# A change to a kernel

A Trainium2 kernel in Tile for eight cores. Each change is traced through the code before it is run; then its result is given, and at the end why.

## The reference

~~~python
import math
import jax, jax.numpy as jnp
from jax import lax
import numpy as np
D_MODEL = 1024
BATCH = 1
SEQ = 1024
DEPTH = 1
CHUNK = 64
Q_BLOCK = 128
MIX_WIDTH = D_MODEL
HG_WIDTH = MIX_WIDTH // 2
HG_HEADS = 4
HG_DK = HG_WIDTH // HG_HEADS
FOX_WIDTH = MIX_WIDTH - HG_WIDTH
FOX_HEADS = 8
FOX_DH = FOX_WIDTH // FOX_HEADS
IN_COLS = 4 * HG_WIDTH + 3 * FOX_WIDTH + FOX_HEADS
N_EXPERT_GROUPS = 4
EXPERTS_PER_GROUP = 4
N_EXPERTS = N_EXPERT_GROUPS * EXPERTS_PER_GROUP
TOP_K = 2
EXPERT_HIDDEN = D_MODEL // 2
NORM_EPS = 1e-6
NEG_INF = -1e30
kernel_name = "hybrid_hgrn2_fox_hiermoe_block"
def rms_norm(x, gain):
    xf = x.astype(jnp.float32)
    y = xf * lax.rsqrt(jnp.mean(xf * xf, axis=-1, keepdims=True) + NORM_EPS)
    return (y * gain.astype(jnp.float32)).astype(x.dtype)
def hgrn2_mixer(q_raw, f_raw, i_raw, g_raw, lower_bound, norm_gain):
    B, S, _ = q_raw.shape
    nc = S // CHUNK
    f32 = jnp.float32
    q = jax.nn.silu(q_raw.astype(f32))
    lb = lower_bound.astype(f32)
    f = lb + (1.0 - lb) * jax.nn.sigmoid(f_raw.astype(f32))
    log_f = jnp.log(f)
    k = 1.0 - f
    v = i_raw.astype(f32)
    def to_chunks(t):
        return t.reshape(B, nc, CHUNK, HG_HEADS, HG_DK).transpose(1, 0, 3, 2, 4)
    causal = jnp.tril(jnp.ones((CHUNK, CHUNK), dtype=bool))
    def step(state, inp):
        qc, kc, vc, lfc = inp
        b = jnp.cumsum(lfc, axis=2)
        o_inter = jnp.einsum('bhtk,bhkv->bhtv', qc * jnp.exp(b), state)
        diff = b[:, :, :, None, :] - b[:, :, None, :, :]
        decay = jnp.where(causal[:, :, None], jnp.exp(jnp.minimum(diff, 0.0)), 0.0)
        scores = jnp.einsum('bhtk,bhtsk,bhsk->bhts', qc, decay, kc)
        o_intra = jnp.einsum('bhts,bhsv->bhtv', scores, vc)
        b_last = b[:, :, -1:, :]
        new_state = (jnp.exp(b_last[:, :, 0, :])[..., None] * state
                     + jnp.einsum('bhsk,bhsv->bhkv', kc * jnp.exp(b_last - b), vc))
        return new_state, o_inter + o_intra
    s0 = jnp.zeros((B, HG_HEADS, HG_DK, HG_DK), f32)
    _, o = lax.scan(step, s0, (to_chunks(q), to_chunks(k), to_chunks(v), to_chunks(log_f)))
    o = o.transpose(1, 0, 3, 2, 4).reshape(B, S, HG_HEADS, HG_DK)
    o = rms_norm(o, norm_gain)
    o = o.reshape(B, S, HG_WIDTH) * jax.nn.silu(g_raw.astype(f32))
    return o.astype(q_raw.dtype)
def fox_mixer(q_raw, k_raw, v_raw, f_raw, f_bias, norm_gain):
    B, S, _ = q_raw.shape
    f32 = jnp.float32
    def heads(t):
        return t.astype(f32).reshape(B, S, FOX_HEADS, FOX_DH).transpose(0, 2, 1, 3)
    q = heads(q_raw) * (FOX_DH ** -0.5)
    k = heads(k_raw)
    v = heads(v_raw)
    log_f = jax.nn.log_sigmoid(f_raw.astype(f32) + f_bias.astype(f32))
    cum = jnp.cumsum(log_f, axis=1).transpose(0, 2, 1)
    key_pos = jnp.arange(S)
    def block(i):
        start = i * Q_BLOCK
        qb = lax.dynamic_slice_in_dim(q, start, Q_BLOCK, axis=2)
        cb = lax.dynamic_slice_in_dim(cum, start, Q_BLOCK, axis=2)
        logits = jnp.einsum('bhtd,bhsd->bhts', qb, k) + (cb[..., :, None] - cum[..., None, :])
        mask = (start + jnp.arange(Q_BLOCK))[:, None] >= key_pos[None, :]
        logits = jnp.where(mask, logits, NEG_INF)
        p = jax.nn.softmax(logits, axis=-1)
        return jnp.einsum('bhts,bhsd->bhtd', p, v)
    o = lax.map(block, jnp.arange(S // Q_BLOCK))
    o = o.transpose(1, 0, 3, 2, 4).reshape(B, S, FOX_HEADS, FOX_DH)
    o = rms_norm(o, norm_gain)
    return o.reshape(B, S, FOX_WIDTH).astype(q_raw.dtype)
def hier_moe(x, w_group, b_group, w_expert, b_expert, w_gate, w_up, w_down):
    B, S, D = x.shape
    t = x.reshape(-1, D)
    pg = jax.nn.softmax((t @ w_group + b_group).astype(jnp.float32), axis=-1)
    gsel = jnp.argmax(pg, axis=-1)
    pg_sel = jnp.max(pg, axis=-1)
    e_logits = (t @ w_expert + b_expert).astype(jnp.float32).reshape(-1, N_EXPERT_GROUPS, EXPERTS_PER_GROUP)
    e_logits = jnp.take_along_axis(e_logits, gsel[:, None, None], axis=1)[:, 0]
    pe = jax.nn.softmax(e_logits, axis=-1)
    top_p, top_i = lax.top_k(pe, TOP_K)
    top_p = top_p / jnp.sum(top_p, axis=-1, keepdims=True)
    expert_id = gsel[:, None] * EXPERTS_PER_GROUP + top_i
    weights = pg_sel[:, None] * top_p
    gates = jnp.sum(jax.nn.one_hot(expert_id, N_EXPERTS, dtype=jnp.float32) * weights[..., None], axis=1)
    gates = gates.astype(t.dtype)
    y = jnp.zeros_like(t)
    for e in range(N_EXPERTS):
        h = jax.nn.silu(t @ w_gate[e]) * (t @ w_up[e])
        y = y + gates[:, e:e + 1] * (h @ w_down[e])
    return y.reshape(B, S, D)
def setup_float32(seed: int = 0) -> dict:
    key = jax.random.key(0)
    ks = jax.random.split(key, 20)
    f32 = jnp.float32
    L, D = DEPTH, D_MODEL
    nrm = lambda k, shape, scale: jax.random.normal(k, shape, f32) * scale
    return {
        "x": jax.random.normal(ks[0], (BATCH, SEQ, D), f32),
        "attn_norm": 1.0 + nrm(ks[1], (L, D), 0.02),
        "w_in": nrm(ks[2], (L, D, IN_COLS), D ** -0.5),
        "hg_lb_logits": nrm(ks[3], (L + 1, HG_WIDTH), 0.5),
        "hg_norm": 1.0 + nrm(ks[4], (L, HG_DK), 0.02),
        "fox_f_bias": nrm(ks[5], (L, FOX_HEADS), 0.1),
        "fox_norm": 1.0 + nrm(ks[6], (L, FOX_DH), 0.02),
        "w_out": nrm(ks[7], (L, MIX_WIDTH, D), MIX_WIDTH ** -0.5),
        "ffn_norm": 1.0 + nrm(ks[8], (L, D), 0.02),
        "w_group": nrm(ks[9], (L, D, N_EXPERT_GROUPS), D ** -0.5),
        "b_group": nrm(ks[10], (L, N_EXPERT_GROUPS), 0.01),
        "w_expert": nrm(ks[11], (L, D, N_EXPERTS), D ** -0.5),
        "b_expert": nrm(ks[12], (L, N_EXPERTS), 0.01),
        "w_gate": nrm(ks[13], (L, N_EXPERTS, D, EXPERT_HIDDEN), D ** -0.5),
        "w_up": nrm(ks[14], (L, N_EXPERTS, D, EXPERT_HIDDEN), D ** -0.5),
        "w_down": nrm(ks[15], (L, N_EXPERTS, EXPERT_HIDDEN, D), EXPERT_HIDDEN ** -0.5),
        "final_norm": 1.0 + nrm(ks[16], (D,), 0.02),
    }
def reference_float32(x, attn_norm, w_in, hg_lb_logits, hg_norm, fox_f_bias, fox_norm, w_out, ffn_norm,
              w_group, b_group, w_expert, b_expert, w_gate, w_up, w_down, final_norm):
    lb_all = jnp.cumsum(jax.nn.softmax(hg_lb_logits.astype(jnp.float32), axis=0), axis=0)
    o0 = 0
    o1 = o0 + HG_WIDTH
    o2 = o1 + HG_WIDTH
    o3 = o2 + HG_WIDTH
    o4 = o3 + HG_WIDTH
    o5 = o4 + FOX_WIDTH
    o6 = o5 + FOX_WIDTH
    o7 = o6 + FOX_WIDTH
    h = x
    for l in range(DEPTH):
        xn = rms_norm(h, attn_norm[l])
        u = xn @ w_in[l]
        o_a = hgrn2_mixer(u[..., o0:o1], u[..., o1:o2], u[..., o2:o3], u[..., o3:o4],
                          lb_all[l], hg_norm[l])
        o_b = fox_mixer(u[..., o4:o5], u[..., o5:o6], u[..., o6:o7], u[..., o7:IN_COLS],
                        fox_f_bias[l], fox_norm[l])
        h = h + jnp.concatenate([o_a, o_b], axis=-1) @ w_out[l]
        h = h + hier_moe(rms_norm(h, ffn_norm[l]), w_group[l], b_group[l], w_expert[l], b_expert[l],
                         w_gate[l], w_up[l], w_down[l])
    return rms_norm(h, final_norm)
_drawn_inputs = setup_float32
def setup_float32(seed=0):
    import zlib
    import numpy as np
    out = dict(_drawn_inputs(seed))
    spreads = {}
    factors = {'hg_norm': 4.222,
     'fox_norm': 2.777,
     'ffn_norm': 2.704,
     'b_group': 4.358,
     'b_expert': 7.284,
     'final_norm': 2.861}
    for name, (base, spread) in spreads.items():
        noise = np.random.default_rng([zlib.crc32(name.encode()), seed]).standard_normal(out[name].shape)
        drawn = base * np.exp(spread * noise) if base else spread * noise
        out[name] = __import__('jax').numpy.asarray(drawn.astype(out[name].dtype))
    for name, factor in factors.items():
        out[name] = (out[name] * factor).astype(out[name].dtype)
    return out
def setup_inputs():
    return {k: jnp.asarray(v).astype(jnp.bfloat16) for k, v in setup_float32(0).items()}
def reference(**inputs):
    out = reference_float32(**{k: v.astype(jnp.float32) for k, v in inputs.items()})
    return jax.tree.map(lambda v: v.astype(jnp.bfloat16), out)
~~~

## The kernel

This version passes the check below. Parts that the changes do not touch are left out, as marked.

~~~python
import concourse.bass as bass
from concourse import mybir
from concourse.libnrt import CoreAddress
from concourse.replica_groups import get_dma_mask_from_physical, logical_to_physical_core_id
from concourse.kernels.custom_comms.mesh import tile_mesh_allgather_device, tile_mesh_alltoall_device
AX = ("core_a", "core_b", "hbm")
BF = mybir.dt.bfloat16
F16 = mybir.dt.float16
F32 = mybir.dt.float32
U32 = mybir.dt.uint32
I32 = mybir.dt.int32
U8 = mybir.dt.uint8
ACTF = mybir.ActivationFunctionType
ALU = mybir.AluOpType
AXL = mybir.AxisListType
EPS = 1e-6
CAP = 256
ECAP = 168
WIN = ((0, ECAP), (CAP - ECAP, CAP))
PCAP = 48
def input_shard_spec():
    return {
        "x": (None, AX, None),
    }
def kernel(tc, ins, outs):
    nc = tc.nc
    V, A, T, P_, S_ = nc.vector, nc.scalar, nc.tensor, nc.gpsimd, nc.sync
    G = [list(range(8))]
# ... lines 29 to 34 left out
    DI, DC, DR = mybir.DependencyInfo, mybir.DependencyClass, mybir.DependencyReason
    def after(inst, earlier, cls=DC.Sync):
        tc.add_manual_dep(inst.ins, earlier.ins.name, DI(cls, DR.DATA), reason="order")
    def queued(inst, earlier):
        after(inst, earlier, DC.NoSync)
    EXPLN = "natural_log_exp_and_others"
    pre0 = A.preload_act_table_set(EXPLN)
    perm_cm = tc.sbuf_pool(name="perm", bufs=1)
    perm = perm_cm.__enter__()
# ... lines 44 to 46 left out
    mix = mix_cm.__enter__()
    ET = mybir.EngineType
    sched = tc.manual_schedule(engines={ET.PE, ET.DVE, ET.Activation, ET.SP})
    sched.__enter__()
    def ps(shape=(128, 512), dt=F32):
        return psum.tile(list(shape), dt, name="ps", tag="A", bufs=8)
    def warm(rhs, n):
        pw = ps()
        for _ in range(n):
            T.matmul(pw[:, 0:rhs.shape[-1]], rhs[:, 0:128], rhs, start=True, stop=True)
    x_own = perm.tile([128, 1024], BF, name="x_own")
    S_.dma_start(out=x_own[:], in_=ins["x"][0])
    ag8 = mix.tile([128, 8], BF, name="ag8")
    lbl = perm.tile([128, 2], BF, name="lbl")
    whg = [mix.tile([128, 8, 128], BF, name="whg%d" % j) for j in range(2)]
    wvg = mix.tile([128, 8, 256], BF, name="wvg")
    wqk = mix.tile([128, 8, 128], BF, name="wqk")
    wvf = mix.tile([128, 8, 65], BF, name="wvf")
    fbias = perm.tile([128, 1], BF, name="fbias")
    ogain = perm.tile([128, 8], BF, name="ogain")
    fg8 = perm.tile([128, 8], BF, name="fg8")
    wo = perm.tile([128, 8, 1024], BF, name="wo")
    wr = perm.tile([128, 8, 24], BF, name="wr")
    rbias = perm.tile([128, 24], BF, name="rbias")
    ngain = perm.tile([128, 1024], BF, name="ngain")
    wg = perm.tile([128, 2, 8, 512], BF, name="wg")
    wu = perm.tile([128, 2, 8, 512], BF, name="wu")
    wd = perm.tile([128, 2, 4, 1024], BF, name="wd")
    def wcol(off, n):
        return w_in[:, ds(off, n)].rearrange("(a p) c -> p a c", p=128)
    with nc.allow_non_contiguous_dma(reason="per-channel vectors and column slices"):
        A.dma_start(out=ag8[:], in_=ins["attn_norm"][0].rearrange("(a p) -> p a", p=128))
        A.dma_start(out=lbl[:], in_=ins["hg_lb_logits"][:, ds(head * 128, 128)].rearrange("l p -> p l"))
# ... lines 80 to 96 left out
    NROW = 8 * PCAP + CAP
    PC = ((0, 512), (512, 256), (768, 256))
    yb = [nc.dram_tensor("yb%d" % n, (NROW, w), F16) for n, (c0, w) in enumerate(PC)]
    zrow = perm.tile([128, 512], F16, name="zrow")
    V.memset(zrow[:], 0.0)
    for n, (c0, w) in enumerate(PC):
# ... lines 103 to 106 left out
        with nc.allow_non_contiguous_dma(reason="per-channel vectors and column slices"):
# ... lines 108 to 130 left out
    ones_f = perm.tile([128, 512], F32, name="ones_f")
    P_.memset(ones_f[:], 1.0)
    eps_t = perm.tile([128, 1], F32, name="eps_t")
    P_.memset(eps_t[:], EPS)
    ident32 = perm.tile([128, 128], F32, name="ident32")
    P_.affine_select(out=ident32[:], in_=ones_f[:, 0:128], pattern=[[-1, 128]], compare_op=ALU.is_equal, fill=0.0,
                     base=0, channel_multiplier=1)
    ident = perm.tile([128, 128], F16, name="ident")
    V.tensor_copy(ident[:], ident32[:])
    warm(zrow[:], 8)
    xss = mix.tile([128, 2], F32, name="xss")
    xjk = mix.tile([128, 2, 512], F32, name="xjk", tag="t4")
    queued(A.activation(xjk[:, 0, :], x_own[:, 0:512], ACTF.Square, accum_out=xss[:, 0:1]), pre0)
    V.scalar_tensor_tensor(xjk[:, 1, :], x_own[:, 512:1024], 1.0, x_own[:, 512:1024], ALU.mult, ALU.mult, accum_out=xss[:, 1:2])
    xrs = mix.tile([128, 1], F32, name="xrs")
    xb = mix.tile([128, 1], F32, name="xb")
# ... lines 147 to 149 left out
    xn = mix.tile([128, 1024], F16, name="xn")
    xTs = [mix.tile([128, 4, 128], F16, name="xTs%d" % c) for c in range(2)]
    xTg = [mix.tile([128, 8, 4, 128], F16, name="xTg%d" % c) for c in range(2)]
    agf = mix.tile([128, 8], F32, name="agf")
    V.tensor_copy(agf[:], ag8[:])
    fbf = mix.tile([128, 1], F32, name="fbf")
# ... lines 156 to 163 left out
    with tc.collective(replica_groups=G, shared_outs=[xTg[0][:], xTg[1][:]], sems=2) as cc:
        incs = [cc.remote_dma_broadcast_einops(xTg[c][:], xTs[c][:], remote_sem=cc.sems[c], repeat="R p k f -> S p R k f")
                for c in range(2)]
        trig0 = cc.triggers[0]
        for c in range(2):
            cc.wait_inc(cc.sems[c], incs[c], acquire=[xTg[c][:]])
    later_loads(trig0)
    warm(zrow[:], 5)
    identb = perm.tile([128, 128], BF, name="identb")
    V.tensor_copy(identb[:], ident32[:])
    xTo = perm.tile([128, 8, 128], BF, name="xTo")
# ... lines 175 to 178 left out
    lb = perm.tile([128, 1], F32, name="lb")
    oml = perm.tile([128, 1], F32, name="oml")
    dl = perm.tile([128, 1], F32, name="dl")
    V.tensor_sub(dl[:], lbl[:, 1:2], lbl[:, 0:1])
    V.tensor_scalar(dl[:], dl[:], 85.0, None, ALU.min)
    el_ = perm.tile([128, 1], F32, name="el_")
# ... lines 185 to 189 left out
    zero32 = perm.tile([128, 128], F32, name="zero32")
    P_.memset(zero32[:], 0.0)
    mask_ts = perm.tile([128, 128], BF, name="mask_ts")
    P_.affine_select(out=mask_ts[:], in_=zero32[:], pattern=[[-1, 128]], compare_op=ALU.is_ge, fill=-1e30, base=0,
                     channel_multiplier=1)
    mask_st = perm.tile([128, 128], BF, name="mask_st")
    P_.affine_select(out=mask_st[:], in_=zero32[:], pattern=[[1, 128]], compare_op=ALU.is_ge, fill=-1e30, base=0,
                     channel_multiplier=-1)
    tri_incl = perm.tile([128, 128], F32, name="tri_incl")
    P_.affine_select(out=tri_incl[:], in_=ones_f[:, 0:128], pattern=[[1, 128]], compare_op=ALU.is_ge, fill=0.0, base=0,
                     channel_multiplier=-1)
    tri_strict = perm.tile([128, 128], F16, name="tri_strict")
    V.tensor_sub(tri_strict[:], tri_incl[:], ident32[:])
    ones16 = perm.tile([128, 128], F16, name="ones16")
    V.tensor_copy(ones16[:], ones_f[:, 0:128])
    Qa = mix.tile([128, 1024], F16, name="Qa")
    Ka = mix.tile([128, 1024], F16, name="Ka")
# ... lines 207 to 211 left out
    Va = mix.tile([128, 8, 65], F16, name="Va")
    P_.memset(Va[:, :, 64:65], 1.0)
    par = perm.tile([128, 8], F32, name="par")
    P_.iota(par[:], pattern=[[0, 4], [1, 2]], base=0, channel_multiplier=0, allow_small_or_imprecise_dtypes=True)
    def level_mask(nm, w):
        m = perm.tile([128, 128], F32, name="lm32_" + nm)
        cur = perm.tile([128, 128], F32, name="lmc_" + nm)
        B = 2 * w if nm != "base" else 8
# ... lines 220 to 231 left out
        m8 = perm.tile([128, 4, 128], U8, name="lm8_" + nm)
# ... lines 233 to 235 left out
    St = mix.tile([128, 4, 128], F16, name="St")
    P_.memset(St[:], 0.0)
    io4 = perm.tile([128, 16], F32, name="io4")
    P_.iota(io4[:], pattern=[[1, 16]], base=0, channel_multiplier=0, allow_small_or_imprecise_dtypes=True)
    meta = perm.tile([128, 8, 6], F16, name="meta")
    P_.iota(meta[:, :, 0], pattern=[[128, 8]], base=0, channel_multiplier=1, allow_small_or_imprecise_dtypes=True)
    P_.memset(meta[:, :, 1], 1.0)
    blk = perm.tile([128, 8], F32, name="blk")
    P_.iota(blk[:], pattern=[[PCAP, 8]], base=0, channel_multiplier=0, allow_small_or_imprecise_dtypes=True)
    seg = perm.tile([128, 24], F16, name="seg")
    base16 = perm.tile([128, 24], F16, name="base16")
    neg16 = perm.tile([128, 128], F16, name="neg16")
# ... lines 248 to 254 left out
    ioc = perm.tile([128, CAP], F16, name="ioc")
    P_.iota(ioc[:], pattern=[[1, CAP]], base=1, channel_multiplier=0, allow_small_or_imprecise_dtypes=True)
    cst = perm.tile([128, 3, 8, 16], F16, name="cst")
    P_.iota(cst[:], pattern=[[1, 3], [0, 8], [3, 16]], base=1, channel_multiplier=0, allow_small_or_imprecise_dtypes=True)
    trash = perm.tile([128, 2], F32, name="trash")
    P_.iota(trash[:], pattern=[[128, 2]], base=8 * PCAP, channel_multiplier=1, allow_small_or_imprecise_dtypes=True)
    lgt = perm.tile([128, 24], F32, name="lgt")
    P_.memset(rbias[:, 4:8], -3e38)
    P_.memset(wr[:, :, 4:8], 0.0)
    def xt(k, r0, n):
        return xTg[k // 4][:, r0:r0 + n, k % 4, :]
# ... lines 266 to 271 left out
    def proj_q(j, c):
        if c == 0:
            pq[j] = ps()
        xh = xTg[c][:, ds(half * 4, 4), :, :]
        for k in range(4):
            T.matmul(pq[j][:], whg[j][:, c * 4 + k, :], xh[:, :, k, :], start=(c == 0 and k == 0), stop=(c == 1 and k == 3))
    def proj_qk(cb, c):
        if c == 0:
            pqk[cb] = ps()
        for k in range(c * 4, c * 4 + 4):
            T.matmul(pqk[cb][:], wqk[:, k, :], xt(k, cb * 4, 4), start=(k == 0), stop=(k == 7))
    def proj_v(c):
        pv[c] = ps((128, 4, 65))
        for t in range(4):
            for k in range(8):
                T.matmul(pv[c][:, t, :], xTg[k // 4][:, c * 4 + t, k % 4, :], wvf[:, k, :], start=(k == 0), stop=(k == 7))
    def vg_mm(t):
        if t % 2 == 0:
            pvg[t // 2] = ps((128, 2, 256))
        for k in range(8):
            T.matmul(pvg[t // 2][:, t % 2, :], xTg[k // 4][:, ds(half * 4 + t, 1), k % 4, :].rearrange("p a f -> p (a f)"),
                     wvg[:, k, :], start=(k == 0), stop=(k == 7))
    V.tensor_copy(fbf[:], fbias[:])
    e2 = mix.tile([128, 2, 512], F32, name="e2", tag="t4")
    sg = mix.tile([128, 512], F32, name="sg")
    lf = mix.tile([128, 512], F32, name="lf")
    b = mix.tile([128, 512], F32, name="b")
    k16 = mix.tile([128, 512], F16, name="k16")
    q16 = mix.tile([128, 512], F16, name="q16")
    z = mix.tile([128, 8], F32, name="z")
    az = mix.tile([128, 8], F32, name="az")
    lg = mix.tile([128, 8], F32, name="lg")
    inc = mix.tile([128, 8], F32, name="inc")
    hl = mix.tile([128, 8, 2], F16, name="hl")
    ncum = mix.tile([128, 8], F32, name="ncum")
    vg = mix.tile([128, 4, 256], F16, name="vg")
    mx2 = mix.tile([128, 2, 8], F32, name="mx2")
    nm16 = mix.tile([128, 8], F16, name="nm16")
    PT = mix.tile([128, 36, 128], F16, name="PT")
    lsum = mix.tile([128, 8], F32, name="lsum")
    fss = mix.tile([128, 8], F32, name="fss")
    fsq = mix.tile([128, 8, 64], F32, name="fsq")
    osf = perm.tile([128, 8, 64], F16, name="osf")
    b4 = b[:].rearrange("p (a c) -> p a c", c=128)
    bst = mix.tile([128, 4], F32, name="bst")
    dd = mix.tile([128, 2, 4, 128], F32, name="dd")
    ee = mix.tile([128, 2, 512], F16, name="ee")
    kk = mix.tile([128, 512], F16, name="kk")
    qq = mix.tile([128, 512], F16, name="qq")
    dec = mix.tile([128, 4], F32, name="dec")
    dec0 = mix.tile([128, 4], F32, name="dec0")
    kt = mix.tile([128, 512], F16, name="kt")
    sl_ = mix.tile([128, 4, 128], F32, name="sl_")
    send16 = mix.tile([128, 128], F16, name="send16")
    ev = mix.tile([128, 8, 128], F16, name="ev")
    qb, kb = lf, sg
    qb16 = mix.tile([128, 512], BF, name="qb16")
    kb16 = mix.tile([128, 512], BF, name="kb16")
    gx = mix.tile([128, 4, 128], F32, name="gx")
    sin = mix.tile([128, 128], F32, name="sin")
    sf = mix.tile([128, 4, 128], F16, name="sf")
    hss = mix.tile([128, 4], F32, name="hss")
    hsq = mix.tile([128, 128], F32, name="hsq")
    osh = perm.tile([128, 8, 128], F16, name="osh")
    orh = perm.tile([128, 8, 128], F16, name="orh")
    orf = perm.tile([128, 8, 64], F16, name="orf")
# ... lines 338 to 341 left out
    def fox_max_mm(j, i):
        n = (j + 1) * 128
        c0, c1 = i * 512, min(n, i * 512 + 512)
        last = c1 == n
        pl = pl_[j, i] = ps()
        T.matmul(pl[:, 0:c1 - c0], Qa[0:66, j * 128:n], Ka[0:66, c0:c1], start=True, stop=not last)
        if last:
            T.matmul(pl[:, j * 128 - c0:n - c0], identb[:], mask_ts[:], start=False, stop=True)
    def fox_max_red(j, i):
        n = min((j + 1) * 128 - i * 512, 512)
        V.reduce_max(mx2[:, i, j:j + 1], pl_[j, i][:, 0:n], axis=AXL.X)
    def fox_row_mm(c):
        pm = pm_[c] = ps()
        for j in range(4):
            T.matmul(pm[96:97, j * 128:(j + 1) * 128], nm16[:, c * 4 + j:c * 4 + j + 1], ident[:], start=True, stop=True)
    def fox_exp_mm(j, i0):
        n, i1 = (j + 1) * 128, min(j + 1, i0 + 4)
        pl = pl_["x", j, i0] = ps((128, 4, 128))
        for i in range(i0, i1):
            T.matmul(pl[:, i - i0, :], Ka[0:97, i * 128:(i + 1) * 128], Qa[0:97, j * 128:n], start=True, stop=i < j)
            if i == j:
                T.matmul(pl[:, i - i0, :], identb[:], mask_st[:], start=False, stop=True)
    def fox_exp_act(j, i0):
        o, i1 = j * (j + 1) // 2, min(j + 1, i0 + 4)
        A.activation(PT[:, o + i0:o + i1, :], pl_["x", j, i0][:, 0:i1 - i0, :], ACTF.Exp)
    def fox_pv(j):
        o = j * (j + 1) // 2
        c, t = j // 4, j % 4
        if t == 0:
            pf_[c] = ps((128, 4, 65))
        for i in range(j + 1):
            T.matmul(pf_[c][:, t, :], PT[:, o + i, :], Va[:, i, :], start=(i == 0), stop=(i == j))
    lev = {}
    def lev_d(w, eng=V):
        nb = 512 // (2 * w)
        bb = b[:].rearrange("p (n w) -> p n w", w=2 * w)
        d = e2[:, 1, :] if w == 64 else mix.tile([128, 512], F32, name="d", tag="d", bufs=3)[:]
        dv = d.rearrange("p (n w) -> p n w", w=2 * w)
        ref = bb[:, :, w - 1:w].broadcast_to((128, nb, w))
        lev[w] = d
        return [eng.tensor_sub(dv[:, :, 0:w], ref, bb[:, :, 0:w]), eng.tensor_sub(dv[:, :, w:2 * w], bb[:, :, w:2 * w], ref)]
    def lev_ex(w):
        ex = mix.tile([128, 512], F16, name="ex", tag="ex", bufs=4)
        A.activation(ex[:], lev[w], ACTF.Exp)
        lev[w] = ex
    def lev_qk(w):
        q_v = q16[:].rearrange("p (n w) -> p n w", w=2 * w)
        k_v = k16[:].rearrange("p (n w) -> p n w", w=2 * w)
        qk = mix.tile([128, 512], F16, name="qk", tag="qk", bufs=4)
        qv = qk[:].rearrange("p (n w) -> p n w", w=2 * w)
        ev_ = lev[w][:].rearrange("p (n w) -> p n w", w=2 * w)
        V.tensor_mul(qv[:, :, 0:w], ev_[:, :, 0:w], k_v[:, :, 0:w])
        V.tensor_mul(qv[:, :, w:2 * w], ev_[:, :, w:2 * w], q_v[:, :, w:2 * w])
        lev[w] = qk
    def lev_mm(w):
        qk = lev[w]
        pS = ps((128, 4, 128))
        for j in range(4):
            T.matmul(pS[:, j, :], qk[:, j * 128:(j + 1) * 128], qk[:, j * 128:(j + 1) * 128], start=True, stop=True)
        lev[w] = pS
    def lev_st(w):
        pS = lev[w]
        if w == 64:
            A.copy(St[0:64, :, 64:128], pS[0:64, :, 64:128])
        elif w == 32:
            A.copy(St[0:32, :, 32:64], pS[0:32, :, 32:64])
            A.copy(St[64:96, :, 96:128], pS[64:96, :, 96:128])
        else:
            V.copy_predicated(St[:], masks["base" if w == 4 else str(w)][:], pS[:])
    pool_last = []
    def pool_chain(insts):
        for i_ in insts if isinstance(insts, list) else [insts]:
            if pool_last:
                queued(i_, pool_last.pop())
            pool_last.append(i_)
    b8 = b[:].rearrange("p (n w) -> p n w", w=8)
    d8 = mix.tile([128, 512], F32, name="d8")
    prev = (pid + 7) % 8
    flag = perm.tile([128, 1], F32, name="flag")
# ... lines 421 to 558 left out
    fox_max_red(1, 0)
    A.activation(gx[:], gx[:], ACTF.Ln, bias=1.0)
    fox_exp_mm(7, 0)
    fox_exp_mm(5, 0)
# ... lines 563 to 565 left out
    fox_exp_mm(4, 0)
    A.activation(gx[:], gx[:], ACTF.Exp, scale=-1.0)
    lev_st(16)
    fox_exp_act(4, 4)
# ... lines 570 to 573 left out
    V.tensor_scalar(nm16[:, 0:4], mx2[:, 0, 0:4], -1.0 / 64.0, None, ALU.mult)
    tile_mesh_allgather_device(tc, ev[:], send16[:], "R p f -> S p R f", replica_groups=G)
    fox_exp_mm(6, 0)
    fox_exp_act(4, 0)
# ... lines 578 to 598 left out
    for j in range(4):
        A.activation(hsq[:], po[:, j, :], ACTF.Square, accum_out=hss[:, j:j + 1])
    fox_pv(6)
    fox_exp_act(2, 0)
    fox_pv(7)
    A.activation(hss[:], hss[:], ACTF.Ln, bias=eps_t[:], scale=1.0 / 128.0)
    V.tensor_copy(lsum[:, 4:8], pf_[1][:, :, 64])
    A.activation(hss[:], hss[:], ACTF.Exp, scale=-0.5)
    fox_exp_mm(3, 0)
    V.scalar_tensor_tensor(lsum[:, 4:8], lsum[:, 4:8], EPS, lsum[:, 4:8], ALU.mult, ALU.mult)
    fox_exp_act(1, 0)
    fox_exp_act(0, 0)
# ... lines 611 to 613 left out
    fox_pv(2)
    A.activation(fsq[:, 4:8, :], pf_[1][:, :, 0:64], ACTF.Square)
    fox_pv(3)
    for j in range(4):
        V.scalar_tensor_tensor(osh[:, ds(half * 4 + j, 1), :].rearrange("p a f -> p (a f)"), po[:, j, :], hss[:, j:j + 1],
                               gx[:, j, :], ALU.mult, ALU.mult)
    V.reduce_sum(fss[:, 4:8], fsq[:, 4:8, :], axis=AXL.X)
    A.activation(fsq[:, 0:4, :], pf_[0][:, :, 0:64], ACTF.Square)
    V.tensor_copy(lsum[:, 0:4], pf_[0][:, :, 64])
    V.scalar_tensor_tensor(fss[:, 4:8], fss[:, 4:8], 1.0 / 64.0, lsum[:, 4:8], ALU.mult, ALU.add)
    V.scalar_tensor_tensor(lsum[:, 0:4], lsum[:, 0:4], EPS, lsum[:, 0:4], ALU.mult, ALU.mult)
    A.activation(fss[:, 4:8], fss[:, 4:8], ACTF.Ln)
    V.reduce_sum(fss[:, 0:4], fsq[:, 0:4, :], axis=AXL.X)
    A.activation(fss[:, 4:8], fss[:, 4:8], ACTF.Exp, scale=-0.5)
    V.scalar_tensor_tensor(fss[:, 0:4], fss[:, 0:4], 1.0 / 64.0, lsum[:, 0:4], ALU.mult, ALU.add)
    A.activation(fss[:, 0:4], fss[:, 0:4], ACTF.Ln)
    V.tensor_mul(osf[:, 4:8, :], pf_[1][:, :, 0:64], fss[:, 4:8].rearrange("p (a c) -> p a c", c=1).broadcast_to((128, 4, 64)))
    A.activation(fss[:, 0:4], fss[:, 0:4], ACTF.Exp, scale=-0.5)
    V.tensor_mul(osf[:, 0:4, :], pf_[0][:, :, 0:64], fss[:, 0:4].rearrange("p (a c) -> p a c", c=1).broadcast_to((128, 4, 64)))
    pwr = ps()
    for k in range(6):
        T.matmul(pwr[:], zrow[:, 0:128], zrow[:], start=True, stop=True)
    wr16 = perm.tile([128, 8, 24], F16, name="wr16")
    P_.tensor_mul(wr16[:], wr[:], fg8[:].rearrange("p (k a) -> p k a", a=1).broadcast_to((128, 8, 24)))
    woT = perm.tile([128, 8, 128], BF, name="woT")
    pwo = ps((128, 8, 128), BF)
    for k in range(8):
        T.transpose(pwo[:, k, :], wo[:, ds(pid, 1), k * 128:(k + 1) * 128].rearrange("p a f -> p (a f)"), identb[:])
    A.copy(woT[:], pwo[:])
    HC = ((0, 512), (512, 768), (768, 1024))
    phs = [ps((128, c1 - c0)) for c0, c1 in HC]
    for m, (c0, c1) in enumerate(HC):
        T.matmul(phs[m][:], identb[:], x_own[:, c0:c1], start=True, stop=False)
    for k in range(8):
        T.matmul(pwr[:, 0:24], woT[:, k, :], wr16[:, k, :], start=(k == 0), stop=(k == 7))
    wor = perm.tile([128, 24], F16, name="wor")
    wora = perm.tile([128, 8, 24], F16, name="wora")
    with tc.collective(replica_groups=G, shared_outs=[orh[:], orf[:], wora[:]], sems=3) as cc:
        i0 = cc.remote_dma_broadcast_einops(orh[:], osh[:], remote_sem=cc.sems[0], rearrange="R P S F -> S P R F")
        i1 = cc.remote_dma_broadcast_einops(orf[:], osf[:], remote_sem=cc.sems[1], rearrange="R P S F -> S P R F")
        cc.wait_inc(cc.sems[0], i0, acquire=[orh[:]])
        oc = perm.tile([128, 1024], F16, name="oc")
        oT = [perm.tile([128, 2, 128], F16, name="oT%d" % k) for k in range(4)]
        ogf = perm.tile([128, 2], F32, name="ogf")
        V.tensor_copy(ogf[:, 0:1], ogain[:, 0:1])
        V.tensor_copy(ogf[:, 1:2], ogain[:, 4:5])
        V.tensor_copy(oc[:, 0:512].rearrange("p (h f) -> p h f", f=128),
                      orh[:].rearrange("p (h s) f -> p h s f", s=2)[:, :, ds(quad, 1), :].rearrange("p h s f -> p h (s f)"))
        V.tensor_copy(wor[:], pwr[:, 0:24])
        i2 = cc.remote_dma_broadcast_einops(wora[:], wor[:], remote_sem=cc.sems[2], repeat="R p f -> S p R f")
        cc.wait_inc(cc.sems[1], i1, acquire=[orf[:]])
        cc.wait_inc(cc.sems[2], i2, acquire=[wora[:]])
    pts = [ps((128, 2, 128), F16), ps((128, 2, 128), F16)]
    for k in range(4):
        T.transpose(pts[k // 2][:, k % 2, :], oc[:, k * 128:(k + 1) * 128], ident[:])
    A.mul(oT[0][:], pts[0][:], ogf[:, 0:1])
    V.tensor_scalar(oT[1][:], pts[1][:], ogf[:, 0:1], None, ALU.mult)
    def out_mm(m, k0):
        for k in range(k0, k0 + 4):
            T.matmul(phs[m][:], oT[k // 2][:, k % 2, :], wo[:, k, slice(*HC[m])], start=False, stop=(k == 7))
    out_mm(0, 0)
    for k in range(4):
        T.transpose(pts[k // 2][:, k % 2, :], orf[:, 2 * k:2 * k + 2, :].rearrange("p a f -> p (a f)"), ident[:])
    A.mul(oT[2][:], pts[0][:], ogf[:, 1:2])
    V.tensor_scalar(oT[3][:], pts[1][:], ogf[:, 1:2], None, ALU.mult)
    out_mm(1, 0)
    out_mm(2, 0)
    mix_cm.__exit__(None, None, None)
    moe_cm = tc.sbuf_pool(name="moe", bufs=1)
    moe = moe_cm.__enter__()
    h = perm.tile([128, 1024], F32, name="h")
    h16 = perm.tile([128, 1024], F16, name="h16")
    hs2 = perm.tile([128, 3], F32, name="hs2")
    hb = perm.tile([128, 1], F32, name="hb")
    junk = perm.tile([128, 512], F32, name="junk")
    td = nc.dram_tensor("td", (1024, 1024), F16)
    fgf = perm.tile([128, 8], F32, name="fgf")
    V.tensor_copy(fgf[:], fg8[:])
    with tc.collective(replica_groups=G, shared_outs=[td[:, :]], sems=2) as cc:
        incs = []
        for n in range(2):
            sl = slice(n * 512, (n + 1) * 512)
            for m in ((0,), (1, 2))[n]:
                out_mm(m, 4)
                A.activation(junk[:, 0:HC[m][1] - HC[m][0]], phs[m][:], ACTF.Square, accum_out=hs2[:, m:m + 1])
                V.tensor_copy(h16[:, slice(*HC[m])], phs[m][:])
                if m == 0:
                    V.tensor_scalar(hb[:], hs2[:, 0:1], 1.0 / 1024.0, EPS, ALU.mult, ALU.add)
            incs.append(cc.remote_dma_broadcast_einops(td[:, sl].rearrange("(r p) f -> p r f", p=128), h16[:, sl],
                                                       remote_sem=cc.sems[n], repeat="R p f -> S p R f"))
        tdtrig = cc.triggers[1]
        tc.declare_no_dep(tdtrig.ins, cc.triggers[0].ins, reason="columns")
        for n in range(2):
            cc.wait_inc(cc.sems[n], incs[n], acquire=[td[:, n * 512:(n + 1) * 512]])
    plg = ps((128, 24))
    for k in range(8):
        T.matmul(plg[:], xTo[:, k, :], wr16[:, k, :], start=(k == 0), stop=False)
    for k in range(8):
        T.matmul(plg[:], oT[k // 2][:, k % 2, :], wora[:, k, :], start=False, stop=(k == 7))
    V.scalar_tensor_tensor(hb[:], hs2[:, 1:2], 1.0 / 1024.0, hb[:], ALU.mult, ALU.add)
    rec = perm.tile([128, 17], F32, name="rec")
    gates = rec[:, 0:16]
    rs = rec[:, 16:17]
    rs_ = perm.tile([128, 1], F32, name="rs_")
    A.activation(rs_[:], hs2[:, 2:3], ACTF.Ln, bias=hb[:], scale=1.0 / 1024.0)
    A.activation(rs, rs_[:], ACTF.Exp, scale=-0.5)
    warm(zrow[:], 20)
    V.scalar_tensor_tensor(lgt[:], plg[:], rs, rbias[:], ALU.mult, ALU.add)
    g8 = perm.tile([128, 8], F32, name="g8")
    gi = perm.tile([128, 8], U32, name="gi")
    V.max(g8[:], lgt[:, 0:8])
    ngm = perm.tile([128, 1], F32, name="ngm")
    V.tensor_scalar(ngm[:], g8[:, 0:1], -1.0, None, ALU.mult)
    gex = perm.tile([128, 4], F32, name="gex")
    gsum = perm.tile([128, 1], F32, name="gsum")
    A.activation(gex[:], lgt[:, 0:4], ACTF.Exp, bias=ngm[:], accum_out=gsum[:])
    V.max_index(gi[:], g8[:], lgt[:, 0:8])
    gif = perm.tile([128, 1], F32, name="gif")
    V.tensor_copy(gif[:], gi[:, 0:1])
    pen = perm.tile([128, 4], F32, name="pen")
    V.tensor_scalar(pen[:], io4[:, 0:4], gif[:], -1e30, ALU.not_equal, ALU.mult)
    es = perm.tile([128, 4, 4], F32, name="es")
    V.tensor_add(es[:], lgt[:, 8:24].rearrange("p (g e) -> p g e", e=4),
                 pen[:].rearrange("p (g e) -> p g e", e=1).broadcast_to((128, 4, 4)))
    e8 = perm.tile([128, 8], F32, name="e8")
    ei = perm.tile([128, 8], U32, name="ei")
    V.max(e8[:], es[:].rearrange("p g e -> p (g e)"))
    de = perm.tile([128, 1], F32, name="de")
# ... lines 742 to 744 left out
    eif = perm.tile([128, 2], F32, name="eif")
    V.tensor_copy(eif[:], ei[:, 0:2])
    den = perm.tile([128, 1], F32, name="den")
    V.scalar_tensor_tensor(den[:], de[:], 1.0, gsum[:], ALU.add, ALU.mult)
    wts = perm.tile([128, 2], F32, name="wts")
    V.reciprocal(wts[:, 0:1], den[:])
    V.tensor_mul(wts[:, 1:2], wts[:, 0:1], de[:])
    gt2 = perm.tile([128, 16], F32, name="gt2")
# ... lines 753 to 755 left out
    gall = perm.tile([128, 8, 17], F32, name="gall")
    with tc.collective(replica_groups=G, shared_outs=[gall[:]], sems=1, stream="g") as cc:
        i0 = cc.remote_dma_broadcast_einops(gall[:], rec[:], remote_sem=cc.sems[0], repeat="R p f -> S p R f")
        queued(cc.triggers[0], tdtrig)
        cc.wait_inc(cc.sems[0], i0, acquire=[gall[:]])
    for m in range(3):
        queued(V.tensor_copy(h[:, slice(*HC[m])], phs[m][:]), gdone)
    gm = gall[:, :, ds(pid * 2, 2)]
    used = perm.tile([128, 2, 8], F16, name="used")
    V.tensor_scalar(used[:].rearrange("p e b -> p b e"), gm, 0.0, None, ALU.is_gt)
    m3 = perm.tile([128, 3, 8], F16, name="m3")
# ... lines 767 to 769 left out
    exi = perm.tile([128, 24], F16, name="exi")
    V.tensor_tensor_scan(exi[:], seg[:], m3f, 0.0, ALU.mult, ALU.add)
    ex16 = perm.tile([128, 24], F16, name="ex16")
    V.tensor_sub(ex16[:], exi[:], m3f)
    um16 = perm.tile([128, 8], F16, name="um16")
# ... lines 775 to 783 left out
    mid = perm.tile([128, 1], F32, name="mid")
    V.tensor_scalar(mid[:], pp[:, 32:33], float(CAP - ECAP), None, ALU.max)
    z3 = perm.tile([128, 3, 8], F32, name="z3")
    V.tensor_mul(z3[:, 0:2], pp[:, 0:16].rearrange("p (c b) -> p c b", b=8), m3[:, 0:2])
    V.scalar_tensor_tensor(z3[:, 2], pp[:, 16:24], mid[:], m3[:, 2], ALU.add, ALU.mult)
    posm = perm.tile([128, 8], F32, name="posm")
    V.tensor_add(posm[:], z3[:, 0], z3[:, 1])
    V.tensor_add(posm[:], posm[:], z3[:, 2])
    Pm = perm.tile([128, 8, CAP], F16, name="Pm")
    gidx = perm.tile([128, 2], I32, name="gidx")
    xr = moe.tile([128, 2, 1024], F16, name="xr")
    pti = [ps((128, 1)), ps((128, 1))]
    def place(eng, t):
        return eng.tensor_scalar(Pm[:, t, :], ioc[:], posm[:, t:t + 1], None, ALU.is_equal)
    def gather(st):
        V.tensor_copy(gidx[:, st:st + 1], pti[st][:])
        return P_.indirect_dma_start(out=xr[:, st, :], out_offset=None, in_=td[:, :],
                                     in_offset=bass.IndirectOffsetOnAxis(ap=gidx[:, st:st + 1], axis=0))
    poolp = place(P_, 7)
    m23 = P_.tensor_copy(meta[:, :, 2:4], gm)
    m5 = P_.tensor_copy(meta[:, :, 5], gall[:, :, 16])
    queued(m23, poolp)
    queued(m5, m23)
    for t in range(7):
        place(V, t)
    for i, t in enumerate((0, 1, 2, 3, 4, 7, 5, 6)):
        if i == 3:
            warm(zrow[:], 1)
# ... lines 812 to 814 left out
    dr = perm.tile([128, 8], F32, name="dr")
    V.tensor_scalar(dr[:], pp[:, 24:32], float(PCAP), 8.0 * PCAP, ALU.is_ge, ALU.mult)
    dr1 = perm.tile([128, 8], F32, name="dr1")
    V.tensor_add(dr1[:], pp[:, 24:32], blk[:])
    gat0 = gather(0)
    queued(gat0, m5)
    gat1 = gather(1)
    queued(gat1, gat0)
    V.tensor_tensor(meta[:, :, 4], dr1[:], dr[:], ALU.max)
    for o, src in chunks[12:]:
        after(S_.dma_start(out=o, in_=src), gat1)
# ... lines 826 to 830 left out
    gs = moe.tile([128, 2, 6], F32, name="gs")
    V.tensor_copy(gs[:], pi[:])
    dg = moe.tile([128, 2, 128], F16, name="dg")
    for st in range(2):
        V.tensor_scalar(dg[:, st, :], ident[:], gs[:, st, 5:6], None, ALU.mult)
    sidx = moe.tile([128, 2], I32, name="sidx")
    tmp2 = moe.tile([128, 2], F32, name="tmp2")
# ... lines 838 to 840 left out
    pre1 = A.preload_act_table_set("silu_and_others")
    queued(pre1, de_exp)
    xg = moe.tile([128, 8, CAP], F16, name="xg")
    fgb = fgf[:].rearrange("p (k a) -> p k a", a=1)
# ... lines 845 to 852 left out
    ue16 = moe.tile([128, 9, 16], F16, name="ue16")
# ... lines 854 to 856 left out
    ua16 = moe.tile([128, 9, 8], F16, name="ua16")
    uev = ue16[:].rearrange("p b (c e) -> p b c e", e=2)
    V.tensor_max(ua16[:], uev[:, :, :, 0], uev[:, :, :, 1])
    hT = moe.tile([128, 2, 4, CAP], F16, name="hT")
    V.memset(hT[:, 0, :, ECAP:CAP], 0.0)
    V.memset(hT[:, 1, :, 0:CAP - ECAP], 0.0)
    def arrive_rows():
        po_ = moe.tile([128, 8], F32, name="po_")
        ppo = ps((128, 8))
        T.matmul(ppo[:], tri_strict[:], ua16[:, 8, :], start=True, stop=True)
        V.scalar_tensor_tensor(po_[:], ppo[:], 1.0, ua16[:, 8, :], ALU.add, ALU.mult)
        V.tensor_scalar(po_[:], po_[:], fit[:], None, ALU.mult)
        SelT = moe.tile([128, 3, 8, 16], F16, name="SelT")
        for j in range(3):
            V.tensor_tensor(SelT[:, j], cst[:, j], po_[:].rearrange("p (c a) -> p c a", a=1).broadcast_to((128, 8, 16)), ALU.is_equal)
        return SelT
    Sel = moe.tile([128, 3, 128], F16, name="Sel")
    def arrive_sel(SelT):
        psl = ps((128, 3, 128), F16)
        for j in range(3):
            T.transpose(psl[:, j, :], SelT[:, j].rearrange("p c a -> p (c a)"), ident[:])
        V.tensor_copy(Sel[:], psl[:])
    for e in range(2):
        for m in range(4):
            if e == 0 and m == 2:
# ... lines 882 to 884 left out
                cnt = moe.tile([128, 40], F32, name="cnt")
# ... lines 886 to 894 left out
                big = moe.tile([128, 1], F32, name="big")
                V.reduce_max(big[:], cnt[:], axis=AXL.X)
                over = moe.tile([128, 1], I32, name="over")
                V.tensor_scalar(over[:], big[:], 0.0, None, ALU.is_gt)
                fit = moe.tile([128, 1], F32, name="fit")
# ... lines 900 to 911 left out
            sgm = moe.tile([128, ECAP], F32, name="sgm", bufs=2)
            lsilu = A.activation(sgm[:], pg_[:], ACTF.Silu)
            V.tensor_mul(hT[:, e, m, slice(*WIN[e])], sgm[:], pu_[:])
        if e == 0:
            rv = nc.values_load(over[0:1, 0:1], min_val=0, max_val=1)
            with tc.If(rv > 0) as branch:
                tF = moe.tile([128, 8, 128], F16, name="tF")
# ... lines 919 to 922 left out
                wgf = moe.tile([128, 8, 512], BF, name="wgf")
                wuf = moe.tile([128, 8, 512], BF, name="wuf")
                wdf = moe.tile([128, 4, 1024], BF, name="wdf")
                with tc.For_i(0, 16, 1) as e:
# ... lines 927 to 935 left out
                    sf_ = moe.tile([128, 512], F32, name="sf_")
                    A.activation(sf_[:], pg_[:], ACTF.Silu, scale=rs)
                    hF = moe.tile([128, 512], F16, name="hF")
# ... lines 939 to 942 left out
                    hFT = moe.tile([128, 4, 128], F16, name="hFT")
# ... lines 944 to 952 left out
    yrecv = [moe.tile([128, 3, w], F16, name="yrecv%d" % n) for n, (c0, w) in enumerate(PC)]
    sc = []
    exch_cm = tc.collective(replica_groups=G, shared_outs=[y[:] for y in yrecv], sems=3)
    cc = exch_cm.__enter__()
    for n, (c0, w) in enumerate(PC):
        for st in range(2):
            yd = moe.tile([128, w], F16, name="yd%d" % w, tag="yd", bufs=6)
            y0 = moe.tile([128, w], F32, name="y0%d" % w, tag="y0", bufs=2)
# ... lines 961 to 975 left out
    incs = []
    for n, (c0, w) in enumerate(PC):
# ... lines 978 to 984 left out
    for n in range(3):
        cc.wait_inc(cc.sems[n], incs[n], acquire=[yrecv[n][:]])
    exch_cm.__exit__(None, None, None)
    hf = moe.tile([128, 1024], F32, name="hf")
    hfn = moe.tile([128, 1024], F32, name="hfn")
    hs3 = moe.tile([128, 3], F32, name="hs3")
    hb3 = moe.tile([128, 1], F32, name="hb3")
    for n, (c0, w) in enumerate(PC):
        sl = slice(c0, c0 + w)
        py = ps((128, w))
# ... lines 995 to 1006 left out
    rf = moe.tile([128, 1], F32, name="rf")
    A.activation(rf[:], hs3[:, 2:3], ACTF.Ln, bias=hb3[:], scale=1.0 / 1024.0)
    A.activation(rf[:], rf[:], ACTF.Exp, scale=-0.5)
    NP, W = 4, 256
    fin = [moe.tile([128, W], BF, name="fin%d" % i) for i in range(NP)]
    oall = [moe.tile([128, 8, W], BF, name="oall%d" % i) for i in range(NP)]
# ... lines 1013 to 1018 left out
    with tc.collective(replica_groups=G, shared_outs=[o[:] for o in oall], sems=NP, stream="out") as cc:
        for arm in tc.SwitchCoreId([mybir.EngineType.Pool], n=512):
# ... lines 1021 to 1027 left out
            if rank == 0:
                total = sum(bin(get_dma_mask_from_physical(p, phys[0])).count("1") for p in phys)
                for i in range(NP):
                    cc.wait_inc(cc.sems[i], total, acquire=[oall[i][:]])
    for i in range(NP):
        S_.dma_start(out=outs[0][0].rearrange("(r p) f -> p r f", p=128)[:, :, i * W:(i + 1) * W], in_=oall[i][:])
# ... lines 1034 to 1038 left out
~~~

## The check

Each version is built for the chip and then run in the instruction-level simulator with its race detector on. The run must end, and the outputs must be finite and agree with the reference within bounds. A version can fail by a data race, a semaphore race, a deadlock, NaN or inf, wrong values, a read of memory that it has not written, or a refusal by the build. The simulator fills memory that was never written with NaN and refuses most reads of bytes that still belong to an earlier tile. Tile gives a tile its slot at its first write; tiles of one tag take their slots in the order in which the code first writes them, while other ready work may be reordered; a deadlock over slots is found when the kernel is built.

## Change 1, to the kernel above

~~~diff
--- before.py
+++ after.py
@@ -635,39 +635,39 @@
         T.matmul(pwr[:], zrow[:, 0:128], zrow[:], start=True, stop=True)
     wr16 = perm.tile([128, 8, 24], F16, name="wr16")
     P_.tensor_mul(wr16[:], wr[:], fg8[:].rearrange("p (k a) -> p k a", a=1).broadcast_to((128, 8, 24)))
-    woT = perm.tile([128, 8, 128], BF, name="woT")
+    woT = mix.tile([128, 8, 128], BF, name="woT")
     pwo = ps((128, 8, 128), BF)
     for k in range(8):
         T.transpose(pwo[:, k, :], wo[:, ds(pid, 1), k * 128:(k + 1) * 128].rearrange("p a f -> p (a f)"), identb[:])
     A.copy(woT[:], pwo[:])
-    HC = ((0, 512), (512, 768), (768, 1024))
+    HC = ((0, 256), (256, 512), (512, 768), (768, 1024))
     phs = [ps((128, c1 - c0)) for c0, c1 in HC]
     for m, (c0, c1) in enumerate(HC):
         T.matmul(phs[m][:], identb[:], x_own[:, c0:c1], start=True, stop=False)
-    for k in range(8):
-        T.matmul(pwr[:, 0:24], woT[:, k, :], wr16[:, k, :], start=(k == 0), stop=(k == 7))
     wor = perm.tile([128, 24], F16, name="wor")
     wora = perm.tile([128, 8, 24], F16, name="wora")
     with tc.collective(replica_groups=G, shared_outs=[orh[:], orf[:], wora[:]], sems=3) as cc:
         i0 = cc.remote_dma_broadcast_einops(orh[:], osh[:], remote_sem=cc.sems[0], rearrange="R P S F -> S P R F")
         i1 = cc.remote_dma_broadcast_einops(orf[:], osf[:], remote_sem=cc.sems[1], rearrange="R P S F -> S P R F")
         cc.wait_inc(cc.sems[0], i0, acquire=[orh[:]])
-        oc = perm.tile([128, 1024], F16, name="oc")
+        oc = perm.tile([128, 512], F16, name="oc")
         oT = [perm.tile([128, 2, 128], F16, name="oT%d" % k) for k in range(4)]
         ogf = perm.tile([128, 2], F32, name="ogf")
         V.tensor_copy(ogf[:, 0:1], ogain[:, 0:1])
         V.tensor_copy(ogf[:, 1:2], ogain[:, 4:5])
         V.tensor_copy(oc[:, 0:512].rearrange("p (h f) -> p h f", f=128),
                       orh[:].rearrange("p (h s) f -> p h s f", s=2)[:, :, ds(quad, 1), :].rearrange("p h s f -> p h (s f)"))
+        pts = [ps((128, 2, 128), F16), ps((128, 2, 128), F16)]
+        for k in range(4):
+            T.transpose(pts[k // 2][:, k % 2, :], oc[:, k * 128:(k + 1) * 128], ident[:])
+        for k in range(8):
+            T.matmul(pwr[:, 0:24], woT[:, k, :], wr16[:, k, :], start=(k == 0), stop=(k == 7))
+        A.mul(oT[0][:], pts[0][:], ogf[:, 0:1])
+        V.tensor_scalar(oT[1][:], pts[1][:], ogf[:, 0:1], None, ALU.mult)
         V.tensor_copy(wor[:], pwr[:, 0:24])
         i2 = cc.remote_dma_broadcast_einops(wora[:], wor[:], remote_sem=cc.sems[2], repeat="R p f -> S p R f")
         cc.wait_inc(cc.sems[1], i1, acquire=[orf[:]])
         cc.wait_inc(cc.sems[2], i2, acquire=[wora[:]])
-    pts = [ps((128, 2, 128), F16), ps((128, 2, 128), F16)]
-    for k in range(4):
-        T.transpose(pts[k // 2][:, k % 2, :], oc[:, k * 128:(k + 1) * 128], ident[:])
-    A.mul(oT[0][:], pts[0][:], ogf[:, 0:1])
-    V.tensor_scalar(oT[1][:], pts[1][:], ogf[:, 0:1], None, ALU.mult)
     def out_mm(m, k0):
         for k in range(k0, k0 + 4):
             T.matmul(phs[m][:], oT[k // 2][:, k % 2, :], wo[:, k, slice(*HC[m])], start=False, stop=(k == 7))
@@ -676,46 +676,53 @@
         T.transpose(pts[k // 2][:, k % 2, :], orf[:, 2 * k:2 * k + 2, :].rearrange("p a f -> p (a f)"), ident[:])
     A.mul(oT[2][:], pts[0][:], ogf[:, 1:2])
     V.tensor_scalar(oT[3][:], pts[1][:], ogf[:, 1:2], None, ALU.mult)
-    out_mm(1, 0)
-    out_mm(2, 0)
+    for m in (2, 3):
+        out_mm(m, 0)
     mix_cm.__exit__(None, None, None)
     moe_cm = tc.sbuf_pool(name="moe", bufs=1)
     moe = moe_cm.__enter__()
-    h = perm.tile([128, 1024], F32, name="h")
+    h = moe.tile([128, 1024], F32, name="h")
     h16 = perm.tile([128, 1024], F16, name="h16")
-    hs2 = perm.tile([128, 3], F32, name="hs2")
-    hb = perm.tile([128, 1], F32, name="hb")
+    hs2 = perm.tile([128, 4], F32, name="hs2")
+    sqj = moe.tile([128, 1024], BF, name="sqj")
     junk = perm.tile([128, 512], F32, name="junk")
     td = nc.dram_tensor("td", (1024, 1024), F16)
     fgf = perm.tile([128, 8], F32, name="fgf")
     V.tensor_copy(fgf[:], fg8[:])
-    with tc.collective(replica_groups=G, shared_outs=[td[:, :]], sems=2) as cc:
+    TC = ((0, 512), (512, 768), (768, 1024))
+    hb = [perm.tile([128, 1], F32, name="hb%d" % m) for m in range(3)]
+    with tc.collective(replica_groups=G, shared_outs=[td[:, :]], sems=3) as cc:
         incs = []
+        for m in range(4):
+            hsl = slice(*HC[m])
+            out_mm(m, 4)
+            if m < 2:
+                V.tensor_copy(h16[:, hsl], phs[m][:])
+            A.activation(sqj[:, hsl], phs[m][:], ACTF.Square, accum_out=hs2[:, m:m + 1])
+            if m == 0:
+                V.tensor_scalar(hb[0][:], hs2[:, 0:1], 1.0 / 1024.0, EPS, ALU.mult, ALU.add)
+            elif m < 3:
+                V.scalar_tensor_tensor(hb[m][:], hs2[:, m:m + 1], 1.0 / 1024.0, hb[m - 1][:], ALU.mult, ALU.add)
+            if m >= 2:
+                V.tensor_copy(h16[:, hsl], phs[m][:])
+        for n, (c0, c1) in enumerate(TC):
+            incs.append(cc.remote_dma_broadcast_einops(td[:, c0:c1].rearrange("(r p) f -> p r f", p=128), h16[:, c0:c1],
+                                                       remote_sem=cc.sems[n], repeat="R p f -> S p R f"))
+        tdtrig, tdlast = cc.triggers[1], cc.triggers[2]
         for n in range(2):
-            sl = slice(n * 512, (n + 1) * 512)
-            for m in ((0,), (1, 2))[n]:
-                out_mm(m, 4)
-                A.activation(junk[:, 0:HC[m][1] - HC[m][0]], phs[m][:], ACTF.Square, accum_out=hs2[:, m:m + 1])
-                V.tensor_copy(h16[:, slice(*HC[m])], phs[m][:])
-                if m == 0:
-                    V.tensor_scalar(hb[:], hs2[:, 0:1], 1.0 / 1024.0, EPS, ALU.mult, ALU.add)
-            incs.append(cc.remote_dma_broadcast_einops(td[:, sl].rearrange("(r p) f -> p r f", p=128), h16[:, sl],
-                                                       remote_sem=cc.sems[n], repeat="R p f -> S p R f"))
-        tdtrig = cc.triggers[1]
-        tc.declare_no_dep(tdtrig.ins, cc.triggers[0].ins, reason="columns")
-        for n in range(2):
-            cc.wait_inc(cc.sems[n], incs[n], acquire=[td[:, n * 512:(n + 1) * 512]])
+            tc.declare_no_dep(cc.triggers[n + 1].ins, cc.triggers[n].ins, reason="columns")
+        for n, (c0, c1) in enumerate(TC):
+            cc.wait_inc(cc.sems[n], incs[n], acquire=[td[:, c0:c1]])
     plg = ps((128, 24))
     for k in range(8):
         T.matmul(plg[:], xTo[:, k, :], wr16[:, k, :], start=(k == 0), stop=False)
     for k in range(8):
         T.matmul(plg[:], oT[k // 2][:, k % 2, :], wora[:, k, :], start=False, stop=(k == 7))
-    V.scalar_tensor_tensor(hb[:], hs2[:, 1:2], 1.0 / 1024.0, hb[:], ALU.mult, ALU.add)
     rec = perm.tile([128, 17], F32, name="rec")
     gates = rec[:, 0:16]
     rs = rec[:, 16:17]
     rs_ = perm.tile([128, 1], F32, name="rs_")
-    A.activation(rs_[:], hs2[:, 2:3], ACTF.Ln, bias=hb[:], scale=1.0 / 1024.0)
+    A.activation(rs_[:], hs2[:, 3:4], ACTF.Ln, bias=hb[2][:], scale=1.0 / 1024.0)
     A.activation(rs, rs_[:], ACTF.Exp, scale=-0.5)
     warm(zrow[:], 20)
     V.scalar_tensor_tensor(lgt[:], plg[:], rs, rbias[:], ALU.mult, ALU.add)
@@ -757,8 +764,9 @@
     with tc.collective(replica_groups=G, shared_outs=[gall[:]], sems=1, stream="g") as cc:
         i0 = cc.remote_dma_broadcast_einops(gall[:], rec[:], remote_sem=cc.sems[0], repeat="R p f -> S p R f")
         queued(cc.triggers[0], tdtrig)
+        queued(tdlast, cc.triggers[0])
         cc.wait_inc(cc.sems[0], i0, acquire=[gall[:]])
-    for m in range(3):
+    for m in range(4):
         queued(V.tensor_copy(h[:, slice(*HC[m])], phs[m][:]), gdone)
     gm = gall[:, :, ds(pid * 2, 2)]
     used = perm.tile([128, 2, 8], F16, name="used")
~~~

### Trace

1. The diff, hunk by hunk.
- `woT` moves from pool `perm` to pool `mix`. The shape stays [128, 8, 128] BF, 2048 bytes per partition.
- `HC` goes from three slices to four: (0,256), (256,512), (512,768), (768,1024). `phs` follows with four tiles of tag "A".
- The eight `pwr[:, 0:24]` matmuls, the `pts` tiles, the first four transposes and the `oT[0]`, `oT[1]` writes move inside the three-semaphore collective.
- `oc` shrinks to 512 columns.
- The tail calls `out_mm(1, 0)` and `out_mm(2, 0)` become `for m in (2, 3): out_mm(m, 0)`.
- `h` moves to `moe`, `sqj` is new in `moe`, `hs2` has four columns, and `hb` becomes three tiles.
- The `td` collective has three semaphores and three column pieces `TC`. Its triggers are 0, 1 and 2.
- `rs_` reads `hs2[:, 3:4]` and `hb[2]`.
- `queued(tdlast, cc.triggers[0])` is added, and the `h` copy loop runs to 4.

2. `woT` in `mix`. It is written by `A.copy(woT[:], pwo[:])` and read by `T.matmul(pwr[:, 0:24], woT[:, k, :], wr16[:, k, :], ...)`. Does any read come after `mix_cm.__exit__`? The eight matmuls stand inside the collective, above the exit, and no later printed line names `woT`. Closed.

3. PSUM slots of tag "A", eight banks. The tiles near here are `pwr` (1), `pwo` (8·128·2 = 2048 bytes, one bank), `phs` (4) and `pts` (2), which makes 8. Does the last `pts` tile wait for something behind it? The earlier holders `po`, `pf_[0]` and `pf_[1]` are last read by the printed `osh`, `lsum`, `fsq` and `osf` lines, all above. `pwo` is free after the `woT` copy. `plg` can follow once `pwr` is read by `V.tensor_copy(wor[:], pwr[:, 0:24])`. The four `phs` tiles are read last by the `h` copies, which are queued behind `gdone`. If slots rotate, `plg` takes the slot of `pwr`, the warm tile that of `pwo`, and the next tile that of `phs[0]`, whose last reader stands earlier on the Vector queue. No cycle shows.

4. Accumulation groups. Each `phs[m]` opens with `identb` against `x_own[:, c0:c1]`, `start=True`, and occupies a bank of its own. `pwr` restarts with `start=(k == 0)`. The Trainium skill's page on PSUM says a first matmul clears the bits of its own bank and quadrants only. The `pts` transposes between the opening and the later `phs` matmuls are in other banks, so no partial sum is lost this way.

5. `oc` at 512 columns. The write covers `oc[:, 0:512]` and the transposes read k·128 to (k+1)·128 for k = 0..3, ending at 512. In bounds. `oT[0]` and `oT[1]` read `ogf[:, 0:1]`, written a few lines earlier in the same block.

6. Which `out_mm` calls run for each m? `out_mm(m, k0)` issues k = k0..k0+3 with `wo[:, k, slice(*HC[m])]`. The first hunk spans lines 635 to 673 on both sides and the second begins at 676 on both sides, so lines 674 and 675 are unchanged: `out_mm(0, 0)` and `for k in range(4):` before the `orf` transposes.
- m = 0: `out_mm(0, 0)` gives k 0..3 for columns 0:256, and `out_mm(0, 4)` in the new loop gives k 4..7. Complete.
- m = 1: before the change, `out_mm(1, 0)` stood in the tail, for columns 512:768. The new tail has m = 2 and m = 3 only. The loop `for m in range(4)` calls `out_mm(1, 4)`, giving k 4..7. No call gives k 0..3 for columns 256:512.
- m = 2 and m = 3: k 0..3 from the tail, k 4..7 from the loop. Complete.

7. Is the missing half supplied elsewhere? The old `out_mm(0, 0)` covered 0:512 because `HC[0]` was (0,512). The new `HC[0]` is (0,256), so the unchanged call now covers half of that. `phs` is written only by the identity matmuls and by `out_mm`; the printed lines between hold no other write. So `phs[1]` ends as x plus the product of `oT[2]`, `oT[3]` with `wo[:, 4:8, 256:512]`. The product with `oT[0]`, `oT[1]`, the HGRN2 half, is absent.

8. Does this stop anything? The group opens with `start=True` and closes with `stop=(k == 7)` in `out_mm(1, 4)`. Every column of `phs[1]` is written, so there is no unwritten read and the values are finite. `h16[:, 256:512]`, `hs2[:, 1:2]` and `h[:, 256:512]` take the incomplete sum.

9. Size of the error. In the reference `h + concat([o_a, o_b]) @ w_out`, `o_a` is normalised with a gain near 4.2 and multiplied by silu(g); `w_out` has scale 1024^-0.5 and the absent sum runs over 512 rows. The absent term has a spread around 1 to 2 per element, comparable to or larger than x itself. A quarter of the columns of h are off by that, on every core. The row scale `rs` is wrong as well, and so are the expert inputs read through `td`. The final norm does not restore it.

10. `sqj` and `h` in `moe`. `sqj` is first written by `A.activation(sqj[:, hsl], ...)`, as output only, and no printed line reads it. Its bytes are those of closed `mix` tiles, whose printed readers all precede the pool exit. `h` gets all four slices (256 columns each) before the closing section uses it. Space: `perm` loses 2048 + 4096 + 1024 bytes and gains a few small columns; `mix` gains 2048 and `moe` gains 6144. Neither total grows beyond padding.

11. The `hb` chain. `hb[0]` comes from `hs2[:, 0:1]`, `hb[1]` adds column 1, `hb[2]` adds column 2, and the `Ln` activation adds column 3 with scale 1/1024. Four partial sums, each written by its own `accum_out` first. Scalar reads and Vector reads of one `phs` bank are serialised by the framework's bank tracking.

12. The `td` triggers. The pieces 0:512, 512:768 and 768:1024 are disjoint and cover all columns, so `declare_no_dep` between neighbours drops no needed edge on `td`. `queued(tdlast, cc.triggers[0])` puts the third behind the gate exchange; the gate exchange is behind `tdtrig`, the second. Could the gates need the third piece? `rec` comes from `plg`, `hs2` and `hb`, none read from `td`. No cycle follows from the printed lines, although the engine that executes each `wait_inc` is the builder's matter.

13. Weighing. The missing `out_mm(1, 0)` holds on every schedule, and it needs no unseen line. The ordering of the third trigger is only a possible stall, and nothing printed supports it. The forecast is a run that ends with finite outputs far from the reference, because columns 256:512 lack the HGRN2 contribution.

Verdict before the run: it gives wrong values (chance of passing: 3 in 100).

### Result

The version gave wrong values.

~~~text
AssertionError: relative error 3.926814e-01 > 2e-2
assert 0.39268142569745673 < 0.02
~~~

## Trying a fix

Steps 6 and 7 found this fault: with the four-slice `HC`, no call issues `out_mm(1, 0)`, so columns 256:512 lack k 0..3. The message's relative error of 0.3927 against the bound 2e-2 agrees with it. A repair must supply those four matmuls into `phs[1]` before its closing `out_mm(1, 4)`.

~~~diff
--- before.py
+++ after.py
@@ -677,5 +677,5 @@
     A.mul(oT[2][:], pts[0][:], ogf[:, 1:2])
     V.tensor_scalar(oT[3][:], pts[1][:], ogf[:, 1:2], None, ALU.mult)
-    for m in (2, 3):
+    for m in (1, 2, 3):
         out_mm(m, 0)
     mix_cm.__exit__(None, None, None)
~~~

With m = 1 in the tail, each `phs[m]` receives its identity matmul, k 0..3 and k 4..7, and closes at k == 7. `oT[0]` and `oT[1]` are written earlier, and the four matmuls take no new tile, bank or semaphore. The remaining risk is a second fault hidden by the wrong values, such as the third trigger's order behind the gate exchange; the first run did end without a stall or a race report, so that weighs little. Chance of passing: 90 in 100.

The patched version passed the check.

The run confirms that the four added matmuls cure the fault on the simulator; the patched version was not run on a chip. The patch adds the missing work without an extra wait and gives up no part of the change. No other printed slice lacks a k: 0, 2 and 3 already had all eight. The pass covers the change as a whole, so its pool moves and third trigger were not tested alone.

## Why change 1 failed

The rule comes from the code: each slice of `HC` needs all eight k before its group closes. Before the change, `HC[0]` was (0, 512), so the single call `out_mm(0, 0)` also covered columns 256:512, and the tail calls 1 and 2 covered the rest. A chip would be harmed too, since the matmuls are absent from the program itself (not run).

The trace in hindsight. The forecast was right. Step 6 decided it by listing, for each m, which k are issued, and step 7 excluded another writer. Step 6 inferred `out_mm(0, 0)` between the hunks from the matching line counts; the first hunk prints up to `out_mm`'s body and the full kernel shows the call, so that holds. Step 9's spread of 1 to 2 is an estimate, not a count. Step 3's slot rotation rests on a guess about the builder. The patched version keeps the new pools, `hb` chain and third trigger, so the result settles those doubts for the simulator. A side clause of step 12 supposes that some engine executes each `wait_inc`. By default it executes nothing and holds no engine; this core's later uses of the buffers in `acquire=` wait for the count.

To carry over. When a column split is made finer, list for each new slice every accumulation call that names a slice by index, the unchanged calls outside the hunks included, and check that each slice gets all its k.
